# A change to a kernel

A Trainium2 kernel in Tile. Each change is traced through the code before it is run; then its result is given, and at the end why.

## The inputs

From the reference program:

~~~python
D_MODEL = 1024
BATCH = 1
SEQ = 512
DEPTH = 2
N_EVEN = (DEPTH + 1) // 2
N_ODD = DEPTH // 2
NSA_HEADS = 8
HEAD_DIM = 64
KV_GROUPS = 2
HEADS_PER_GROUP = NSA_HEADS // KV_GROUPS
N_BRANCH = 3
CMP_BLOCK = 32
CMP_STRIDE = 16
CMP_HIDDEN = 128
SEL_BLOCK = 64
SEL_TOPK = 8
WINDOW = 512
Q_BLOCK = 128
FORCE_BONUS = 1e4
NEG = -1e30
POOL_WIDTH = D_MODEL // 2
POOL_WINDOWS = (2, 4, 8, 16)
POOL_GROUPS = len(POOL_WINDOWS)
POOL_GROUP_DIM = POOL_WIDTH // POOL_GROUPS
NSA_WIDTH = NSA_HEADS * HEAD_DIM
KV_WIDTH = KV_GROUPS * HEAD_DIM
GATE_WIDTH = NSA_HEADS * N_BRANCH
IN_WIDTH = NSA_WIDTH + N_BRANCH * 2 * KV_WIDTH + GATE_WIDTH + POOL_WIDTH
MIX_WIDTH = NSA_WIDTH + POOL_WIDTH
CONV_WIDTH = 31
FFN_HIDDEN = -(-8 * D_MODEL // (3 * 256)) * 256
kernel_name = "hybrid_nsa_pool_conformer_swiglu"
_drawn_inputs = setup_inputs
def setup_inputs(seed: int = 0) -> dict:
    key = jax.random.key(seed)
    keys = iter(jax.random.split(key, 32))
    def nrm(shape, scale):
        return jax.random.normal(next(keys), shape, jnp.float32) * scale
    def gain(shape):
        return 1.0 + nrm(shape, 0.05)
    dh = HEAD_DIM
    return {
        "x": nrm((BATCH, SEQ, D_MODEL), 1.0),
        "mix_norm": gain((DEPTH, D_MODEL)),
        "ffn_norm": gain((DEPTH, D_MODEL)),
        "nsa_w_in": nrm((N_EVEN, D_MODEL, IN_WIDTH), D_MODEL ** -0.5),
        "cmp_pos_k": nrm((N_EVEN, CMP_BLOCK, dh), 0.1),
        "cmp_pos_v": nrm((N_EVEN, CMP_BLOCK, dh), 0.1),
        "cmp_k_w1": nrm((N_EVEN, CMP_BLOCK * dh, CMP_HIDDEN), (CMP_BLOCK * dh) ** -0.5),
        "cmp_k_w2": nrm((N_EVEN, CMP_HIDDEN, dh), CMP_HIDDEN ** -0.5),
        "cmp_v_w1": nrm((N_EVEN, CMP_BLOCK * dh, CMP_HIDDEN), (CMP_BLOCK * dh) ** -0.5),
        "cmp_v_w2": nrm((N_EVEN, CMP_HIDDEN, dh), CMP_HIDDEN ** -0.5),
        "pool_w": nrm((N_EVEN, POOL_GROUPS, POOL_GROUP_DIM, POOL_GROUP_DIM), POOL_GROUP_DIM ** -0.5),
        "pool_scale": gain((N_EVEN, POOL_WIDTH)),
        "mix_w_out": nrm((N_EVEN, MIX_WIDTH, D_MODEL), MIX_WIDTH ** -0.5),
        "conv_w_pw1": nrm((N_ODD, D_MODEL, 2 * D_MODEL), D_MODEL ** -0.5),
        "conv_b_pw1": nrm((N_ODD, 2 * D_MODEL), 0.02),
        "conv_w_dw": nrm((N_ODD, CONV_WIDTH, D_MODEL), CONV_WIDTH ** -0.5),
        "conv_b_dw": nrm((N_ODD, D_MODEL), 0.02),
        "conv_ln_g": gain((N_ODD, D_MODEL)),
        "conv_ln_b": nrm((N_ODD, D_MODEL), 0.02),
        "conv_w_pw2": nrm((N_ODD, D_MODEL, D_MODEL), D_MODEL ** -0.5),
        "conv_b_pw2": nrm((N_ODD, D_MODEL), 0.02),
        "ffn_w_gate": nrm((DEPTH, D_MODEL, FFN_HIDDEN), D_MODEL ** -0.5),
        "ffn_w_up": nrm((DEPTH, D_MODEL, FFN_HIDDEN), D_MODEL ** -0.5),
        "ffn_w_down": nrm((DEPTH, FFN_HIDDEN, D_MODEL), FFN_HIDDEN ** -0.5),
        "final_norm": gain((D_MODEL,)),
    }
def setup_inputs(seed=0):
    import zlib
    import numpy as np
    out = dict(_drawn_inputs(seed))
    spreads = {}
    factors = {'cmp_pos_k': 25.488,
     'conv_b_pw1': 5.523,
     'conv_b_dw': 3.191,
     'conv_ln_b': 6.6,
     'conv_b_pw2': 4.08}
    for name, (base, spread) in spreads.items():
        noise = np.random.default_rng([zlib.crc32(name.encode()), seed]).standard_normal(out[name].shape)
        drawn = base * np.exp(spread * noise) if base else spread * noise
        out[name] = __import__('jax').numpy.asarray(drawn.astype(out[name].dtype))
    for name, factor in factors.items():
        out[name] = (out[name] * factor).astype(out[name].dtype)
    return out
~~~

## The kernel

This version passes the check below. Parts that the changes do not touch are left out, as marked.

~~~python
from contextlib import ExitStack
import numpy as np
import concourse.bass as bass
from concourse import mybir
F32 = mybir.dt.float32
F32R = mybir.dt.float32r
AF = mybir.ActivationFunctionType
ALU = mybir.AluOpType
PSUM = bass.MemoryType.PSUM
P = 128
T = 512
D = 1024
KT = D // P
TB = T // P
NH = 8
DH = 64
# ... lines 17 to 21 left out
UW = D
POOLW = (2, 4, 8, 16)
ALL = slice(0, T)
# ... lines 25 to 29 left out
C_ATT = 388
# ... lines 31 to 35 left out
C_Q = 1088
# ... lines 37 to 39 left out
V_MN = 0
V_FN = 16
# ... lines 42 to 48 left out
V_BP2 = 332
V_PK = 340
V_PV = 356
NVEC = 372
PH = 4
NTZ = 37 * PH
VT = 5
PRB = 8
SLACK = 1.0
TZLAG = 1
# ... lines 59 to 64 stand in the diff
PREP2 = 17
WB = 3
VERB = True
LOG = []
BANKS = {"A": 2, "B": 3, "C": 2, "D": 1}
LAG = 2
def body(tc, I, out, dbg=None):
    nc = tc.nc
    dbg = dbg or {}
    pins = [False]
    wrote, used, rings = {}, {}, {}
    def tile_of(ap):
        n = ap.tensor.name
        return n if n[:2] != "cp" else f"{n}.{ap.offset}"
    def ready(ap):
        return wrote.get(tile_of(ap), (0.0,))[0]
    class Engine:
# ... lines 82 to 84 left out
        def __getattr__(self, name):
            def emit(*args, **kw):
# ... lines 87 to 92 left out
                waits = [wrote.get(tile_of(a)) for a in aps[parts:]]
                if not parts:
                    waits.append(used.get(tile_of(out)))
                start = max([self.t] + [w[0] + 0.06 for w in waits if w and w[1] is not self])
# ... lines 97 to 108 left out
        def __init__(self, pool, key=None):
            self.pool, self.key = pool, key
        def tile(self, shape, dtype, name, tag=None, bufs=1):
            t = self.pool.tile(shape, dtype, name=name, tag=tag or name, bufs=bufs)
            ring = rings.setdefault((id(self), tag or name), [])
            ring.append(tile_of(t))
            if len(ring) > bufs:
                used[tile_of(t)] = used.get(ring[-1 - bufs])
            return t
    def cols(ap):
        n = 1
        for d in ap.shape[1:]:
            n *= d
        return n
    V = Engine(nc.vector, lambda o, aps, n=0: 0.1 + (n or cols(o)) / 960)
    S = Engine(nc.scalar, lambda o, aps, n=0: (0.11 if len(aps) < 3 else 0.2) + (n or cols(o)) / 1220)
    G = Engine(nc.gpsimd, lambda o, aps, n=0: 0.15 + (n or cols(o)) / 476 + 0.5 * ((n or cols(o)) <= 4))
    V.chain = G.chain = 0.12
    E = Engine(nc.tensor, lambda o, aps, n=0: 0 if n else max(128, cols(o)) * (4 if aps[-1].dtype == F32 else 1) / 2400)
    class Task:
        def __init__(self, engines, end=None, when=None):
            self.engines = engines if isinstance(engines, tuple) else (engines,)
            self.time, self.when, self.begun = end, when, end is not None
        @property
        def end(self):
            return self.when() if self.when else self.time
        @end.setter
        def end(self, v):
            self.time, self.begun = v, True
    queue = []
    DBG = [0]
    slots = {}
# ... lines 141 to 146 left out
    def put(engines, fn, deps=(), prio=0.0, after=(), n=T):
        t = Task(engines)
        t.fn, t.deps, t.prio, t.after, t.steps = fn, deps, prio, after, None
        t.cost = {e: e.cost(None, [], n) for e in t.engines}
        queue.append(t)
        return t
    def slot(tag, bufs):
        ring = slots.setdefault(tag, [])
        free = ring[-bufs] if len(ring) >= bufs else []
        prev = ring[-1][:1] if ring else []
        ring.append([])
        return ring[-1], free, prev
    def plan_run(goal=None):
        while queue and not (goal and all(t.end is not None for t in goal)):
# ... lines 161 to 167 left out
            for e in (E, V, S, G):
                c = None
                for r, t in ready_at:
# ... lines 171 to 173 left out
                    if len(t.engines) > 1:
                        def over(o):
                            wait = sum(u.cost[o] for q, u in ready_at if u is not t and u.engines == (o,) and u.prio < t.prio and q <= o.t + 0.5)
# ... lines 177 to 179 left out
                    key = (max(start, e.t + 0.05), t.prio)
# ... lines 181 to 200 left out
                if what():
                    break
            else:
                idle = [e for e in (V, S) if e.fill]
                if DBG[0] > 3000 and 1:
                    print("STUCK", [(e.t, bool(e.fill)) for e in (E,V,S,G)], slots.keys())
                    for t in queue[:12]: print(t.fn, [e.eng for e in t.engines][:1], t.prio, [d.end for d in flat(t.deps)], [d.end for d in flat(t.after)], getattr(t.fn,'__defaults__',None))
                    raise RuntimeError("no step is ready")
# ... lines 209 to 214 stand in the diff
        return len(units) - 1
    w_in, w_vg = I["w_in"], I["w_vg"]
    u_kc, u_vc = unit(w_in[4]), unit(w_in[5])
    u_q = [unit(w_in[0])]
    u_ks = unit(w_in[6])
    u_c1 = [unit(I["w_c1"][j]) for j in range(4)]
    u_c2 = unit(I["w_c2"])
    u_vg = [unit(w_vg[:, 0:840]), unit(w_vg[:, 840:1680]), unit(w_vg[:, 1680:2240])]
    u_kw = unit(w_in[7])
# ... lines 224 to 234 left out
    u_p1 = [(unit(I["w_p1"][i]), unit(I["w_p1"][KT + i])) for i in range(KT)]
    u_p2 = [[unit(I["w_p2"][j]) for j in range(KT)] for _ in range(2)]
    u_f1 = [(gu_units(1, c), dn_units(1, c)) for c in range(len(FCH))]
    u_last = dn_units(1, len(FCH) - 1)
    with tc.tile_pool(name="cn", bufs=1) as cn, tc.tile_pool(name="wp", bufs=1) as wp, \
            tc.tile_pool(name="xp", bufs=1) as xp, tc.tile_pool(name="ps", bufs=1, space=PSUM) as pp:
        cn, wp, xp, pp = (Timed(v) for v in (cn, wp, xp, pp))
        con = cn.tile([P, C_ATT], F32, name="con")
        vec = cn.tile([P, NVEC], F32, name="vec")
# ... lines 244 to 257 stand in the diff
            while st["high"] < min(n, len(units)):
                i = st["high"]
                load_to(i + 1)
                cols = units[i].shape[1]
                h = wp.tile([P, UW], F32R, name=f"wh{i}", tag="wh", bufs=WB)
                S.activation(h[:, :cols], raws[i][:, :cols], AF.Copy)
                highs[i] = h
                st["high"] += 1
        def low_to(n, e=V):
            while st["low"] < min(n, len(units)):
                i = st["low"]
                high_to(i + 1)
                cols = units[i].shape[1]
                lo = wp.tile([P, UW], F32R, name=f"wl{i}", tag="wl", bufs=WB)
                r, h = raws.pop(i), highs.pop(i)
                e.tensor_tensor(lo[:, :cols], r[:, :cols], h[:, :cols].bitcast(F32), op=ALU.subtract)
                split_units[i] = (h, lo)
                st["low"] += 1
        def get(i, ahead=3):
            low_to(max(i + 1, i + ahead - 1))
# ... lines 278 to 294 stand in the diff
        def mm3(ps, wh, wl, ah, al, first, last):
            E.matmul(ps, wh, ah, start=first, stop=False)
            E.matmul(ps, wh, al, start=False, stop=False)
            E.matmul(ps, wl, ah, start=False, stop=last)
        def linear(ps, w, hs, n=KT, off=0, first=True, last=True):
            wh, wl = w
            for k in range(n):
                c = slice((off + k) * P, (off + k + 1) * P)
                mm3(ps, wh[:, c], wl[:, c], hs[k][0], hs[k][1], first and k == 0, last and k == n - 1)
        def hilo(src, name, pool, tag, bufs, cols=T, g=None):
            h = pool.tile([P, cols], F32R, name=name + "h", tag=tag + "h", bufs=bufs)
            lo = pool.tile([P, cols], F32R, name=name + "l", tag=tag + "l", bufs=bufs)
            split(src, h, lo, g)
            return h, lo
        def split(src, h, lo, g=None):
# ... lines 310 to 315 left out
        def inv_sqrt(acc, eps, tag, bc, seg=ALL, sp=None, bank="D", keep=None):
            n = seg.stop - seg.start
            nb = n // P
            if sp is None:
                sp = psum(bank, "st" + tag, 8)
# ... lines 321 to 336 left out
        class Norm:
            def __init__(self, tag, gcol=None, pool=xp):
                self.tag, self.gcol = tag, gcol
                self.bc = xp.tile([P, T], F32, name="bc" + tag, tag="bc", bufs=1)
                self.acc = xp.tile([P, T], F32, name="acc" + tag, tag="acc", bufs=1)
                if gcol is not None:
                    self.hs = [tuple(pool.tile([P, T], F32R, name=f"xs{tag}{j}{p}", tag="xs" + p, bufs=KT) for p in "hl")
                               for j in range(KT)]
                self.sq, self.r = {}, []
            def add(self, j, seg=ALL):
                self.scalar(j, seg)
                self.vector(j, seg)
# ... lines 349 to 354 left out
                    self.sq[j] = xp.tile([P, T], F32, name=f"sq{self.tag}{seg.start}{j}", tag="sq", bufs=2)
                    S.activation(self.sq[j][:, seg], x[j][:, seg], AF.Square)
            def vector(self, j, seg=ALL):
                if self.gcol is not None:
                    h, lo = (v[:, seg] for v in self.hs[j])
# ... lines 360 to 363 left out
            def stages(self, seg=ALL, bank="D"):
                return inv_sqrt(self.acc, 1e-6, f"{self.tag}{seg.start}", self.bc, seg, bank=bank, keep=self.r)
        def gate_up(l, c, fp, us, nm, hid, seg=ALL, after=None, norm=None):
            n = seg.stop - seg.start
            hs = [tuple(v[:, seg] for v in h) for h in nm.hs]
            bc = nm.bc[:, seg]
            after = after or (lambda: None)
            late = []
            for i in range(FCH[c]):
# ... lines 373 to 375 left out
                h, lo = (v[:, seg] for v in hid[i])
# ... lines 377 to 382 left out
                def gate():
# ... lines 384 to 397 left out
                V.tensor_tensor(a, u_ps, a, op=ALU.mult)
                S.activation(h, a, AF.Copy)
                late.append(lambda a=a, h=h, lo=lo: V.tensor_tensor(lo, a, h.bitcast(F32), op=ALU.subtract))
                if i == FCH[c] - 1:
                    late.pop()()
        def down(l, c, us, hid, seg=ALL, after=None):
            hs = [tuple(v[:, seg] for v in h) for h in hid]
            for j in range(KT):
                d_ps = psum("C", f"d{l}{c}{j}{seg.start}", seg.stop - seg.start)
                linear(d_ps, get(us[j]), hs, n=FCH[c])
# ... lines 408 to 413 stand in the diff
        def dump(name, ap):
# ... lines 415 to 439 stand in the diff
                S.activation(h, c2, AF.Copy)
                V.tensor_tensor(lo, c2, h.bitcast(F32), op=ALU.subtract)
                pab = psum("C", "pab")
                for u in range(4):
                    wh, wl = get(u_c1[u])
                    half = u // 2
                    o = pab[:, half * 256:half * 256 + 256]
                    for i in range(4):
                        a = (u % 2) * 4 + i
                        s0 = 2 * half
                        rh, rl = (v[:, a, s0:s0 + 64].rearrange("p s k -> p (s k)") for v in (h, lo))
                        mm3(o, rh, rl, wh[:, 256 * i:256 * i + 256], wl[:, 256 * i:256 * i + 256], a == 0, a == 7)
                hn = cm.tile([P, T], F32, name="hn")
                S.activation(hn, pab, AF.Copy)
                hp = psum("C", "hp", P)
                for kv in range(2):
                    for half in range(2):
                        E.matmul(hp[:, DH * kv:DH * kv + DH], hn[:, half * 256 + P * kv:half * 256 + P * kv + P],
                                         att[:, C_SEL + P * kv + DH * half:C_SEL + P * kv + DH * half + DH], start=half == 0, stop=half == 1)
# ... lines 459 to 465 stand in the diff
                    linear(ps, w, hs[2 * c:2 * c + 2], n=2, off=2 * c, first=c == 0, last=c == 3)
                    yield
# ... lines 468 to 500 stand in the diff
            gkl = cm.tile([P, 64], F32R, name="gkl")
            gek2 = ge[:, 0]
            S.activation(gkh, gek2, AF.Copy)
            V.tensor_tensor(gkl, gek2, gkh.bitcast(F32), op=ALU.subtract)
            kps = psum("C", "kcmp", 64)
            mm3(kps, c2h[:, 0:P], c2l[:, 0:P], gkh, gkl, True, True)
            kch = at.tile([P, 64], F32R, name="kch")
            kcl = at.tile([P, 64], F32R, name="kcl")
            S.activation(kch, kps, AF.Copy)
            V.tensor_tensor(kcl, kps, kch.bitcast(F32), op=ALU.subtract)
# ... lines 511 to 527 left out
            vh = [at.tile([P, 5, P], F32R, name=f"vh{b}") for b in range(TB)]
            vl = [at.tile([P, 5, P], F32R, name=f"vl{b}") for b in range(TB)]
            for b in range(TB):
                for v in (vh[b], vl[b]):
                    G.memset(v.bitcast(F32)[:, :, 0:DH], 0.0)
            gate = at.tile([P, TB, 24], F32, name="gate")
            vw = [get(u_vg[0], 3), get(u_vg[1], 2), get(u_vg[2], 1)]
            for b in range(TB):
                ps = psum("A", f"v{b}", 280)
                ts = slice(b * P, (b + 1) * P)
                for k in range(KT):
                    wh, wl = vw[k // 3]
                    c = slice((k % 3) * 280, (k % 3 + 1) * 280)
                    E.matmul(ps, hs[k][0][:, ts], wh[:, c], start=k == 0, stop=False)
# ... lines 542 to 554 stand in the diff
            cms.close()
            ips = ExitStack()
            ap = Timed(ips.enter_context(tc.tile_pool(name="ap", bufs=1)))
            o_ps, ct = {}, {}
            def cmp_probs(pr):
                g = pr // 2
                sp = psum("C", f"cs{pr}", 256)
                for b in range(TB):
# ... lines 563 to 573 left out
                m = ap.tile([P, TB, 2], F32, name=f"cm{pr}", tag="cm", bufs=2)
# ... lines 575 to 599 left out
            CHUNKS = ((0,), (1, 3), (2,))
            items = [(pr, s, br) for pr in range(4) for s in range(2) for br in (1, 2)]
            probs, parts = {}, {}
            def scores(n, b):
                pr, s, br = items[n]
# ... lines 605 to 716 left out
            for j in range(KT):
                ps = psum("A", f"op{j}")
                linear(ps, get(u_out[j]), mixed)
                V.tensor_tensor(x[j], ps, x[j], op=ALU.add)
                dump(f"x0_{j}", x[j])
        nm = Norm("f0", V_FN)
        for j in range(KT):
            nm.add(j)
# ... lines 725 to 731 stand in the diff
            return i - VT
        def tap(i, k):
            return vec[:, V_DW + i * CW + k:V_DW + i * CW + k + 1]
        def toeplitz_weights(i, g):
            w = vph[:, NTZ * i0(i) + 36 * g:NTZ * i0(i) + 36 * g + 36].rearrange("p (d a) -> p d a", a=PH)
            G.tensor_tensor(tz[i0(i)][:, g], base.to_broadcast([P, 9, PH, 32]), w.unsqueeze(3).to_broadcast([P, 9, PH, 32]), op=ALU.mult)
        with tc.tile_pool(name="f0", bufs=1) as fp:
            fp = Timed(fp)
            for c in range(len(FCH)):
# ... lines 741 to 746 left out
                if c == len(FCH) - 1:
                    nm = Norm("m1", V_MN + KT)
# ... lines 749 to 755 left out
        hs, bc = nm.hs, nm.bc
        cvs = ExitStack()
        cv = Timed(cvs.enter_context(tc.tile_pool(name="cv", bufs=1)))
        H = T // 2
        z = [cv.tile([P, CW - 1 + T], F32, name=f"z{i}") for i in range(VT)]
        zp = [cv.tile([P, PH, 8 + T // PH], F32, name=f"zp{i}") for i in range(VT, KT)]
        zo = [cv.tile([P, T], F32, name=f"zo{i}") for i in range(VT, KT)]
        for v in z:
            G.memset(v[:, 0:CW - 1], 0.0)
# ... lines 765 to 771 stand in the diff
            v = z[i][:, CW - 1:] if i < VT else zo[i - VT]
            return v[:, seg]
        class Conv:
            def __init__(self, i):
                self.i = i
                self.left = list(range(CW))
                self.ps, self.acc = [], None
                self.turn = self.adds = 0
                jobs.append(self)
            def src(self, k):
# ... lines 782 to 791 left out
            def scalar(self):
                k = self.left.pop()
                if self.acc is None:
                    self.acc = cv.tile([P, T], F32, name=f"cl{self.i}", tag="cl", bufs=2)
                    S.activation(self.acc, self.src(k), AF.Identity, scale=tap(self.i, k), bias=vec[:, V_BDW + self.i:V_BDW + self.i + 1])
                    return
                pr = cv.tile([P, T], F32, name=f"pr{self.i}{k}", tag="pr", bufs=PRB)
# ... lines 799 to 801 left out
                def add(e):
                    e.tensor_tensor(self.acc, self.acc, pr, op=ALU.add)
                    self.adds -= 1
                    adds[0] -= 1
# ... lines 806 to 831 left out
        def scalar_step():
            left = sum(len(j.left) for j in jobs)
            if adds[0] >= PRB or max(G.t, S.t) + (adds[0] + 1) * 1.33 > V.t + left * 0.7 + SLACK:
                return False
            for j in jobs:
                if ready(z[j.i]) > S.t + 0.2 or len(j.left) < 1 + (not j.ps) + (j.acc is None):
                    continue
                if j.acc is None and sum(o.acc is not None for o in jobs) >= 2:
                    continue
                j.scalar()
# ... lines 842 to 873 stand in the diff
                norm = nm.stages()
                a = put(E, lambda e: next(norm), [a], -30)
                a = put(V, lambda e: next(norm), [Task(G, None, lambda: ready(nm.r[0]) if nm.r else None)], -30, after=[a])
            g, g_use = product("B", u_p1[i][1], hs, f"pg{i}", prio + 5.6)
            if i == 0:
                a = put(E, lambda e: next(norm, None), [a], -30)
            ta_use, ta_free, ta_prev = slot("ta", 1)
            tg_use, tg_free, tg_prev = slot("tg", 2)
            tile = {}
# ... lines 883 to 889 stand in the diff
            a_use.append(ta)
            g_use.append(tg)
            sg = put(S, lambda e: e.activation(tile["tg"], tile["tg"], AF.Sigmoid, bias=vec[:, V_BP1 + KT + i:V_BP1 + KT + i + 1]), [tg], prio + 8)
            gates.append(sg)
            def gated(e):
                o = z[i][:, CW - 1:] if i < VT else tile["ta"]
                e.scalar_tensor_tensor(o, tile["ta"], vec[:, V_BP1 + i:V_BP1 + i + 1], tile["tg"], op0=ALU.add, op1=ALU.mult)
                if i < VT:
# ... lines 898 to 903 left out
            def shuffle(g):
                def f(e):
                    for q in range(PH):
                        dst = zp[i - VT][32 * q:32 * q + 32, g, 8:]
                        src = tile["ta"][32 * g:32 * g + 32, q:T:PH]
                        if e is S:
                            S.activation(dst, src, AF.Copy)
                        else:
                            V.tensor_copy(dst, src)
                return f
            sh = [put((V, S), shuffle(g), [zt], prio + 9.5, n=4 * P) for g in range(PH)]
            ta_use += sh
            return sh
        def toeplitz(i, zs, prio):
            parts = ((0, 1, 2), (3,))
            t = None
# ... lines 920 to 935 stand in the diff
                                S.activation(dst, src, AF.Identity, bias=bias)
                            else:
                                V.tensor_scalar(dst, src, bias, None, op0=ALU.add)
                        yield
                t = put(E, f, [zs, free], prio, after=[prev, t])
                un = put((V, S), untangle, [t], prio + 8, n=T)
                un.cost = {V: 0.94 * len(groups), S: len(groups)}
                uses.extend((t, un))
# ... lines 944 to 946 left out
            def f(e):
                if hf not in mu:
                    mu[hf] = psum("DA"[hf], f"mu{hf}", H)
                E.matmul(mu[hf], ones, zc(i, HALF[hf]), start=count[hf] == 0, stop=count[hf] == KT - 1)
                count[hf] += 1
            return put(E, f, [done[i], *mu_free[hf]], prio, after=mu_prev[hf])
        def layer_norm(hf, prio, engs):
# ... lines 954 to 958 left out
            ctr, sums, prev = [], [], []
# ... lines 960 to 970 left out
            for i in range(KT):
                q_use, q_free, q_prev = slot("pr", PRB)
                def center(e, i=i):
                    e.scalar_tensor_tensor(zc(i, seg), mu[hf], -1.0 / D, zc(i, seg), op0=ALU.mult, op1=ALU.add)
                def square(e, i=i):
                    sqs[i] = cv.tile([P, T], F32, name=f"lsq{hf}{i}", tag="pr", bufs=PRB)[:, :H]
                    S.activation(sqs[i], zc(i, seg), AF.Square)
                ctr.append(put(V, center, [mean[hf]], prio + 0.1 * i, n=H))
                sq = put(S, square, [ctr[-1], q_free], prio + 0.1 * i, after=q_prev, n=H)
                q_use.append(sq)
                if hf == 0:
                    if i in PAIRS:
# ... lines 983 to 985 left out
                        sq = t
# ... lines 987 to 992 left out
                    def add(e, i=i):
                        e.tensor_tensor(sqs[0], sqs[0], sqs[i], op=ALU.add)
# ... lines 995 to 1012 left out
            for i in range(KT):
# ... lines 1014 to 1019 left out
                def high(e, i=i, zi=zi):
                    if not yx:
                        yx.extend(tuple(xp.tile([P, T], F32R, name=f"ys{k}{p}", tag="xs" + p, bufs=KT) for p in "hl") for k in range(KT))
                    ys[hf, i] = tuple(v[:, seg] for v in yx[i])
                    if e is S:
                        S.activation(ys[hf, i][0], zi, AF.Copy)
                    else:
                        e.tensor_copy(ys[hf, i][0], zi)
                def low(e, i=i, zi=zi):
                    e.tensor_tensor(ys[hf, i][1], zi, ys[hf, i][0].bitcast(F32), op=ALU.subtract)
# ... lines 1030 to 1033 left out
                lo = put((V, G), low, [h], p + 0.5, n=H)
                res.append([h, lo])
            return res
        def rsqrt_tasks(box, sums, eps, name, prio, free=(), prev=(), tag="C"):
# ... lines 1038 to 1040 left out
            def power(e):
                box["r"] = xp.tile([P, TB], F32, name="r" + name, tag="rr", bufs=2)
                G.tensor_tensor(box["r"][:, 0:2], box["v"][:, 0:2], con[:, C_HALF:C_HALF + 2], op=ALU.pow)
            def diag(e):
                box["dg"] = cv.tile([P, H], F32, name="dg" + name, tag="dg", bufs=1)
                for b in range(2):
                    V.tensor_scalar(box["dg"][:, b * P:(b + 1) * P], ident, box["r"][:, b:b + 1], None, op0=ALU.mult)
            def spread(e):
                box["bp"] = psum(tag, "bp" + name, H)
                E.matmul(box["bp"], ones, box["dg"], start=True, stop=True)
            first = t = put(V, var, [sums], prio, n=2)
# ... lines 1052 to 1059 stand in the diff
        zs = {}
        gates = []
        at_tile = 11.2
        for i in range(KT):
            zs[i] = first_products(i, at_tile * i)
            if i - TZLAG >= VT:
                tzt.append(toeplitz(i - TZLAG, zs[i - TZLAG], at_tile * i + 8))
        for i in range(KT - TZLAG, KT):
            tzt.append(toeplitz(i, zs[i], 91 + i))
        table = cv.tile([P, 1], F32, name="table")
# ... lines 1070 to 1072 left out
        for hf in range(2):
# ... lines 1074 to 1079 left out
        yt = {0: layer_norm(0, 100, None)}
        plan_run(tzt)
        tzs.close()
        nms = ExitStack()
        n1 = Timed(nms.enter_context(tc.tile_pool(name="n1", bufs=1, side="right")))
        nm = Norm("f1", V_FN + KT, n1)
        yt[1] = layer_norm(1, LNB, None)
        accs, fin_stats = [], []
        for hf, seg in enumerate(HALF):
# ... lines 1089 to 1113 stand in the diff
                    V.scalar_tensor_tensor(nm.hs[j][1][:, seg], x[j][:, seg], vec[:, V_FN + KT + j:V_FN + KT + j + 1],
                                           nm.hs[j][0][:, seg].bitcast(F32), op0=ALU.mult, op1=ALU.subtract)
                def square(e, j=j, seg=seg):
                    if j:
                        nm.sq[j] = xp.tile([P, T], F32, name=f"sqf1{seg.start}{j}", tag="sq", bufs=2)
                    S.activation((nm.sq[j] if j else nm.acc)[:, seg], x[j][:, seg], AF.Square)
                def add(e, j=j, seg=seg):
                    e.tensor_tensor(nm.acc[:, seg], nm.acc[:, seg], nm.sq[j][:, seg], op=ALU.add)
                r = put(V, residual, [t], p + 2.5, n=H)
# ... lines 1123 to 1126 left out
                if j:
                    q_use, q_free, q_prev = slot("sq", 2)
                    sq = put(S, square, [r, q_free], p + 3.5 + late, after=q_prev, n=H)
                    acct = put((V, G), add, [sq, acct], p + 4 + late, n=H)
                    q_use.extend((sq, acct))
                else:
                    acct = put(S, square, [r], p + 3.5 + late, n=H)
            if hf == 0:
# ... lines 1135 to 1140 left out
                first, bpt = rsqrt_tasks(box, [t], 1e-6, "f1", 150, tag="D")
                put(S, lambda e: e.activation(nm.bc[:, HALF[0]], box["bp"], AF.Copy), [bpt], 150, n=H)
        plan_run()
        V.fill = S.fill = None
        for j in range(KT):
            dump(f"x2_{j}", x[j])
        pins[0] = False
        E.t = V.t = 0
# ... lines 1149 to 1157 left out
        for hf, us in enumerate((u_f1[-1][1], u_last)):
# ... lines 1159 to 1190 left out
    for pr in range(4):
# ... lines 1192 to 1194 left out
    for kv in range(2):
# ... lines 1196 to 1214 left out
    pos = [a(v)[0].reshape(16, P).T for v in (cmp_pos_k, cmp_pos_v)]
    dw = a(conv_w_dw)[0].reshape(CW, KT, P).transpose(2, 1, 0).reshape(P, KT * CW)
    vec = np.concatenate([_cols(mix_norm), _cols(ffn_norm), _cols(final_norm), _cols(a(pool_scale)[0]),
                          _cols(a(conv_b_pw1)[0]), dw, _cols(a(conv_b_dw)[0]), _cols(a(conv_ln_g)[0]),
                          _cols(a(conv_ln_b)[0]), _cols(a(conv_b_pw2)[0]), pos[0], pos[1]], axis=1)
# ... lines 1220 to 1225 left out
    vph = np.concatenate([t4, b4], axis=2).reshape(P, KT * NTZ)
    c1 = np.concatenate([a(v)[0].reshape(16, P, P) for v in (cmp_k_w1, cmp_v_w1)], axis=2)
    c1 = c1.reshape(4, 4, P, 256).transpose(0, 2, 1, 3).reshape(4, P, 1024)
    c2 = np.concatenate([a(cmp_k_w2)[0]] * 2 + [a(cmp_v_w2)[0]] * 2, axis=1)
# ... lines 1230 to 1245 left out
    I = {k: nc.dram_tensor("in_" + k, v.shape, F32, kind="ExternalInput").ap() for k, v in arrs.items()}
# ... lines 1247 to 1252 left out
~~~

## The check

Each version is built for the chip and then run in the instruction-level simulator with its race detector on. The run must end, and the outputs must be finite and agree with the reference within bounds. A version can fail by a data race, a semaphore race, a deadlock, NaN or inf, wrong values, a read of memory that it has not written, or a refusal by the build. The simulator fills memory that was never written with NaN and refuses most reads of bytes that still belong to an earlier tile. Tile gives a tile its slot at its first write; tiles of one tag take their slots in the order in which the code first writes them, while other ready work may be reordered; a deadlock over slots is found when the kernel is built. The race detector takes semaphore waits and drains, with what follows from them, as order. Queue order serves between TensorE's matmuls and transposes, except in the row-tile case below; on another engine it does not order a compute instruction's write after an earlier compute instruction's read, whatever the distance. It also counts as data races, when nothing orders them, two engines on one PSUM bank and 32-partition quadrant, reads included; two matmuls from different row tiles of one tiling mode into one bank and quadrant; and two Pool instructions in which different Q7 cores both read or both write the same 16 partitions, the cores being counted from each operand's start partition. A wait on an engine's compute instruction covers its earlier compute instructions. Most reads of SBUF or PSUM bytes last written under another tensor's name are refused, padding included.

## Change 1, to the kernel above

~~~diff
--- before.py
+++ after.py
@@ -59,6 +59,8 @@
 MEANS = 97
 LEAD = 2
 LATE1 = 20
+SQP = 8
+SQ0 = "SSSSSSSS"
 ONPOOL = range(105, 140)
 PAIRS = (1, 3)
 LNB = 118
@@ -209,6 +211,13 @@
                 DBG[0] += 1
                 for e in idle:
                     e.t += 0.1
+    loads = [1.7]
+    def fetch(dst, src):
+        nc.sync.dma_start(dst, src)
+        loads[0] = max(loads[0], (used.get(tile_of(dst)) or (0.0,))[0] + 1.5) + cols(dst) * P * 4 / 360e3
+        wrote[tile_of(dst)] = (loads[0] + 1.0, None)
+    def loaded(tile):
+        return Task(S, None, lambda: ready(tile))
     units = []
     def unit(ap):
         units.append(ap)
@@ -244,14 +253,14 @@
         x = [xp.tile([P, T], F32, name=f"x{j}") for j in range(KT)]
         ident = con[:, C_ID:C_ID + P]
         ones = con[:, C_ONE:C_ONE + P]
-        raws, highs, split_units = {}, {}, {}
+        prods, raws, highs, split_units = {}, {}, {}, {}
         st = {"load": 0, "high": 0, "low": 0}
         def load_to(n):
             while st["load"] < min(n, len(units)):
                 i = st["load"]
-                cols = units[i].shape[1]
+                n = units[i].shape[1]
                 r = wp.tile([P, UW], F32, name=f"raw{i}", tag="raw", bufs=3)
-                nc.sync.dma_start(r[:, :cols], units[i])
+                fetch(r[:, :n], units[i])
                 raws[i] = r
                 st["load"] += 1
         def high_to(n):
@@ -278,17 +287,17 @@
             high_to(i + ahead)
             load_to(i + ahead + 2)
             return split_units.pop(i)
-        nc.sync.dma_start(vec, I["vec"])
-        nc.sync.dma_start(x[0], I["x"][0])
+        fetch(vec, I["vec"])
+        fetch(x[0], I["x"][0])
         load_to(1)
         for j in range(1, KT):
-            nc.sync.dma_start(x[j], I["x"][j])
+            fetch(x[j], I["x"][j])
         load_to(2)
-        nc.sync.dma_start(con, I["con"][:, 0:C_ATT])
+        fetch(con, I["con"][:, 0:C_ATT])
         aps = ExitStack()
         at = Timed(aps.enter_context(tc.tile_pool(name="at", bufs=1)))
         att = at.tile([P, NATT], F32, name="att")
-        nc.sync.dma_start(att, I["con"][:, C_ATT:])
+        fetch(att, I["con"][:, C_ATT:])
         load_to(3)
         def psum(tag, name, cols=T):
             return pp.tile([P, cols], F32, name=name, tag=tag, bufs=BANKS[tag])
@@ -408,6 +417,51 @@
                 V.tensor_tensor(x[j][:, seg], d_ps, x[j][:, seg], op=ALU.add)
                 if after:
                     after(j)
+        split_at, uses_of, last_split, begun = {}, {}, [], []
+        def plan_begin():
+            for v in (split_at, uses_of, slots):
+                v.clear()
+            begun[:] = st["high"], st["low"]
+            last_split[:] = Task(S, 0.0), Task(V, 0.0)
+            pins[0] = True
+        def unit_split(i, prio):
+            if i not in split_at:
+                hi = []
+                if i >= begun[0]:
+                    arrived = Task(S, None, lambda: ready(raws[i]) if i in raws else 0.0)
+                    hi = [put(S, lambda e: high_to(i + 1), [uses_of.get(i - WB, []), arrived], prio, after=last_split[:1], n=D)]
+                    last_split[0] = hi[0]
+                def low(e):
+                    low_to(i + 1, e)
+                    load_to(i + 4)
+                lo = []
+                if i >= begun[1]:
+                    lo = [put((V, G) if i in ONPOOL else V, low, [hi, uses_of.get(i - WB, [])], prio, after=last_split[1:], n=D)]
+                    last_split[1] = lo[0]
+                split_at[i] = lo
+                uses_of[i] = []
+            return split_at[i]
+        def product(tag, u, hs, key, prio, deps=(), n=T, by_k=None, lead=None, ahead=4, at=0):
+            uses, free, prev = slot(tag, BANKS[tag])
+            ready_w = [unit_split(u, max(prio - ahead, at)), free, *deps]
+            def f(e, ks=range(KT)):
+                for k in ks:
+                    if k == 0:
+                        prods[key] = psum(tag, key, n)
+                        prods[key, 0] = split_units.pop(u)
+                    linear(prods[key], prods[key, 0], [hs(k) if callable(hs) else hs[k]], n=1, off=k, first=k == 0, last=k == KT - 1)
+                    yield
+            if by_k is None:
+                t = put(E, f, ready_w, prio, after=prev)
+                uses.append(t)
+            else:
+                for k in range(KT):
+                    t = put(E, lambda e, k=k: f(e, (k,)), [ready_w, by_k[k]], prio if lead is None else lead + 0.1 * k, after=[t] if k else prev)
+                    if k == 0:
+                        uses.append(t)
+                uses.append(t)
+            uses_of[u].append(t)
+            return t, uses
         def run(gen):
             for _ in gen:
                 pass
@@ -415,25 +469,90 @@
             if name in dbg:
                 nc.sync.dma_start(dbg[name], ap)
         nm = Norm("m0", V_MN)
-        for j in range(KT):
-            nm.add(j)
-        run(nm.stages())
-        hs, rr, bc = nm.hs, nm.r[0], nm.bc
+        hs, bc = nm.hs, nm.bc
         with aps:
             cms = ExitStack()
             cm = Timed(cms.enter_context(tc.tile_pool(name="cm", bufs=1)))
             c2 = cm.tile([P, 8, 66, 2], F32, name="c2", tag="c2")
+            plan_begin()
+            table = cm.tile([P, 1], F32, name="table0")
+            G.memset(table, 1.0)
+            put(S, lambda e: e.activation(table, table, AF.Square), [], -1, n=1)
+            split_x = []
+            acct = None
+            for j in range(KT):
+                def high(e, j=j):
+                    S.activation(nm.hs[j][0], x[j], AF.Copy, scale=vec[:, V_MN + j:V_MN + j + 1])
+                def low(e, j=j):
+                    V.scalar_tensor_tensor(nm.hs[j][1], x[j], vec[:, V_MN + j:V_MN + j + 1], nm.hs[j][0].bitcast(F32),
+                                           op0=ALU.mult, op1=ALU.subtract)
+                def square(e, j=j):
+                    if j:
+                        nm.sq[j] = xp.tile([P, T], F32, name=f"sqm0{j}", tag="sq", bufs=2)
+                    o = nm.sq[j] if j else nm.acc
+                    if e is S:
+                        S.activation(o, x[j], AF.Square)
+                    else:
+                        e.tensor_tensor(o, x[j], x[j], op=ALU.mult)
+                def add(e, j=j):
+                    e.tensor_tensor(nm.acc, nm.acc, nm.sq[j], op=ALU.add)
+                h = put(S, high, [loaded(x[j])], 1 + 0.1 * j)
+                split_x.append(put(V, low, [h], 1 + 0.1 * j))
+                q_use, q_free, q_prev = slot("sq", 2)
+                sq = put({'S': S, 'G': G}[SQ0[j]], square, [loaded(x[j]), q_free if j else []], SQP + 0.1 * j, after=q_prev if j else ())
+                if j:
+                    acct = put((V, G), add, [sq, acct], SQP + 0.1 * j)
+                    q_use.extend((sq, acct))
+                else:
+                    acct = sq
+            norm = nm.stages()
+            t = put(E, lambda e: next(norm), [acct, loaded(con)], 0)
+            t = put(V, lambda e: next(norm), [Task(G, None, lambda: ready(nm.r[0]) if nm.r else None)], 0, after=[t])
+            bct = put(E, lambda e: next(norm, None), [t], 0)
             for kv, u in enumerate((u_kc, u_vc)):
-                ps = psum("A", f"c{kv}")
-                linear(ps, get(u), hs)
+                t, uses = product("A", u, hs, f"c{kv}", 5 * kv, by_k=split_x, ahead=5)
+                pos = vec[:, V_PK + 16 * kv:V_PK + 16 * kv + 16].rearrange("p (h a) -> p a h", h=2)
+                G.tensor_copy(c2[:, :, 0:66:65, kv], vec[:, V_PK + 16 * kv:V_PK + 16 * kv + 16].rearrange("p (h a) -> p a h", h=2))
+                def phases(e, kv=kv):
+                    for g in range(2):
+                        for par in range(2):
+                            q0, o0 = g * DH, par * DH
+                            src = prods[f"c{kv}"][q0:q0 + DH, :].rearrange("p (m e two) -> p two e m", e=8, two=2)[:, par]
+                            sc = bc[q0:q0 + DH, :].rearrange("p (m e two) -> p two e m", e=8, two=2)[:, par]
+                            V.tensor_tensor(c2[o0:o0 + DH, :, 1 + 32 * g:33 + 32 * g, kv], src, sc, op=ALU.mult)
+                            yield
+                uses.append(put(V, phases, [t, bct], 5 * kv + 5))
+            qs, kk = {}, {}
+            def q_split(pr, src):
+                q = xp.tile([P, T], F32, name=f"qf{pr}", tag="sq", bufs=2)
+                V.scalar_tensor_tensor(q, src, att[:, C_Q + pr:C_Q + pr + 1], bc, op0=ALU.mult, op1=ALU.mult)
+                s = at.tile([P, 2, T], F32R, name=f"qs{pr}")
+                S.activation(s[0:DH, 0], q[0:DH], AF.Copy)
+                S.activation(s[DH:P, 1], q[DH:P], AF.Copy)
+                V.tensor_tensor(s[DH:P, 0], q[0:DH], s[0:DH, 0].bitcast(F32), op=ALU.subtract)
+                V.tensor_tensor(s[0:DH, 1], q[DH:P], s[DH:P, 1].bitcast(F32), op=ALU.subtract)
+                qs[pr] = s
+            def k_split(br, src):
+                k = xp.tile([P, T], F32, name=f"kf{br}", tag="sq", bufs=2)
+                V.tensor_tensor(k, src, bc, op=ALU.mult)
+                kk[br] = []
                 for g in range(2):
-                    for par in range(2):
-                        q0, o0 = g * DH, par * DH
-                        src = ps[q0:q0 + DH, :].rearrange("p (m e two) -> p two e m", e=8, two=2)[:, par]
-                        sc = bc[q0:q0 + DH, :].rearrange("p (m e two) -> p two e m", e=8, two=2)[:, par]
-                        V.tensor_tensor(c2[o0:o0 + DH, :, 1 + 32 * g:33 + 32 * g, kv], src, sc, op=ALU.mult)
-                pos = vec[:, V_PK + 16 * kv:V_PK + 16 * kv + 16].rearrange("p (h a) -> p a h", h=2)
-                G.tensor_copy(c2[:, :, 0:66:65, kv], pos)
+                    h = at.tile([P, T], F32R, name=f"kh{br}{g}")
+                    lo = at.tile([P, T], F32R, name=f"kl{br}{g}")
+                    a = slice(g * DH, (g + 1) * DH)
+                    b = slice((1 - g) * DH, (2 - g) * DH)
+                    S.activation(h[a], k[a], AF.Copy)
+                    S.activation(h[b], k[a], AF.Copy)
+                    V.tensor_tensor(lo[a], k[a], h[a].bitcast(F32), op=ALU.subtract)
+                    V.tensor_tensor(lo[b], k[a], h[a].bitcast(F32), op=ALU.subtract)
+                    kk[br].append((h, lo))
+            t, uses = product("B", u_q[0], hs, "q0", 10, split_x, ahead=5)
+            uses.append(put(V, lambda e: q_split(0, prods["q0"]), [t, bct, acct, loaded(att)], 15))
+            q_done = uses[-1]
+            t, uses = product("B", u_ks, hs, "k1", 15, split_x, ahead=5)
+            uses.append(put(V, lambda e: k_split(1, prods["k1"]), [t, bct, q_done], 20))
+            plan_run()
+            pins[0] = False
             def cmp_hidden():
                 h = cm.tile([P, 8, 66, 2], F32R, name="c2h")
                 lo = cm.tile([P, 8, 66, 2], F32R, name="c2l")
@@ -459,7 +578,6 @@
                 ge = cm.tile([P, 2, DH], F32, name="ge")
                 S.activation(ge.rearrange("p k n -> p (k n)"), hp, AF.Gelu_apprx_tanh)
                 return ge
-            qs = {}
             def steps(ps, u):
                 w = get(u)
                 for c in range(4):
@@ -468,33 +586,7 @@
             def make_q(pr):
                 ps = psum("A", f"q{pr}")
                 yield from steps(ps, u_q[pr])
-                q = xp.tile([P, T], F32, name=f"qf{pr}", tag="sq", bufs=2)
-                V.scalar_tensor_tensor(q, ps, att[:, C_Q + pr:C_Q + pr + 1], bc, op0=ALU.mult, op1=ALU.mult)
-                s = at.tile([P, 2, T], F32R, name=f"qs{pr}")
-                S.activation(s[0:DH, 0], q[0:DH], AF.Copy)
-                S.activation(s[DH:P, 1], q[DH:P], AF.Copy)
-                V.tensor_tensor(s[DH:P, 0], q[0:DH], s[0:DH, 0].bitcast(F32), op=ALU.subtract)
-                V.tensor_tensor(s[0:DH, 1], q[DH:P], s[DH:P, 1].bitcast(F32), op=ALU.subtract)
-                qs[pr] = s
-            def make_k(u, br):
-                ps = psum("A", f"k{br}")
-                linear(ps, get(u), hs)
-                k = xp.tile([P, T], F32, name=f"kf{br}", tag="sq", bufs=2)
-                V.tensor_tensor(k, ps, bc, op=ALU.mult)
-                r = []
-                for g in range(2):
-                    h = at.tile([P, T], F32R, name=f"kh{br}{g}")
-                    lo = at.tile([P, T], F32R, name=f"kl{br}{g}")
-                    a = slice(g * DH, (g + 1) * DH)
-                    b = slice((1 - g) * DH, (2 - g) * DH)
-                    S.activation(h[a], k[a], AF.Copy)
-                    S.activation(h[b], k[a], AF.Copy)
-                    V.tensor_tensor(lo[a], k[a], h[a].bitcast(F32), op=ALU.subtract)
-                    V.tensor_tensor(lo[b], k[a], h[a].bitcast(F32), op=ALU.subtract)
-                    r.append((h, lo))
-                return r
-            run(make_q(0))
-            kk = {1: make_k(u_ks, 1)}
+                q_split(pr, ps)
             ge = cmp_hidden()
             c2h, c2l = get(u_c2)
             gkh = cm.tile([P, 64], F32R, name="gkh")
@@ -542,13 +634,15 @@
                     E.matmul(ps, hs[k][0][:, ts], wl[:, c], start=False, stop=False)
                     E.matmul(ps, hs[k][1][:, ts], wh[:, c], start=False, stop=k == KT - 1)
                 src = ps[:, 0:256].rearrange("p (v d) -> p v d", v=4)
-                S.activation(vh[b][:, 0:4, DH:P], src, AF.Copy, scale=rr[:, b:b + 1])
-                V.scalar_tensor_tensor(vl[b][:, 0:4, DH:P], src, rr[:, b:b + 1], vh[b].bitcast(F32)[:, 0:4, DH:P],
+                S.activation(vh[b][:, 0:4, DH:P], src, AF.Copy, scale=nm.r[0][:, b:b + 1])
+                V.scalar_tensor_tensor(vl[b][:, 0:4, DH:P], src, nm.r[0][:, b:b + 1], vh[b].bitcast(F32)[:, 0:4, DH:P],
                                                op0=ALU.mult, op1=ALU.subtract)
-                V.tensor_scalar(gate[:, b], ps[:, 256:280], rr[:, b:b + 1], None, op0=ALU.mult)
+                V.tensor_scalar(gate[:, b], ps[:, 256:280], nm.r[0][:, b:b + 1], None, op0=ALU.mult)
             S.activation(gate, gate, AF.Sigmoid)
             gv = gate.rearrange("p b (h c) -> p c h b", c=3)
-            kk[2] = make_k(u_kw, 2)
+            pk = psum("A", "k2")
+            linear(pk, get(u_kw), hs)
+            k_split(2, pk)
             dump("gate", gate)
             def vf(v):
                 return v.rearrange("p v d -> p (v d)")
@@ -725,7 +819,7 @@
         tzs = ExitStack()
         tzp = Timed(tzs.enter_context(tc.tile_pool(name="tz", bufs=1, side="right")))
         vph = tzp.tile([P, NTZ * (KT - VT)], F32, name="vph")
-        nc.sync.dma_start(vph, I["vph"][:, NTZ * VT:])
+        fetch(vph, I["vph"][:, NTZ * VT:])
         tz = [tzp.tile([P, PH, 9, PH, 32], F32, name=f"tz{i}") for i in range(VT, KT)]
         base = con[:, C_REP:C_REP + P].rearrange("p (o a b) -> p o a b", o=1, a=PH)
         def i0(i):
@@ -765,7 +859,7 @@
         for v in zp:
             G.memset(v[:, :, 0:8], 0.0)
         bl = cv.tile([P, T], F32, name="bl")
-        ps, mu, ys, yx = {}, {}, {}, []
+        mu, ys, yx = {}, {}, []
         jobs, done = [], {i: [Task(V)] if i < VT else [] for i in range(KT)}
         adds = [0, 0]
         def zc(i, seg):
@@ -842,32 +936,6 @@
                 return True
             return False
         V.fill, S.fill = vector_step, scalar_step
-        def unit_split(i, prio):
-            if i not in split_at:
-                hi = [] if i < begun[0] else [put(S, lambda e: high_to(i + 1), [uses_of.get(i - WB, [])], prio, after=last_split[:1], n=D)]
-                if hi:
-                    last_split[0] = hi[0]
-                def low(e):
-                    low_to(i + 1, e)
-                    load_to(i + 4)
-                lo = [] if i < begun[1] else [put((V, G) if i in ONPOOL else V, low, [hi, uses_of.get(i - WB, [])], prio, after=last_split[1:], n=D)]
-                if lo:
-                    last_split[1] = lo[0]
-                split_at[i] = lo
-                uses_of[i] = []
-            return split_at[i]
-        def product(tag, u, hs, key, prio, deps=(), n=T):
-            uses, free, prev = slot(tag, BANKS[tag])
-            def f(e):
-                ps[key] = psum(tag, key, n)
-                w = split_units.pop(u)
-                for k in range(KT):
-                    linear(ps[key], w, hs[k:k + 1], n=1, off=k, first=k == 0, last=k == KT - 1)
-                    yield
-            t = put(E, f, [unit_split(u, prio - 4), free, *deps], prio, after=prev)
-            uses_of[u].append(t)
-            uses.append(t)
-            return t, uses
         def first_products(i, prio):
             a, a_use = product("A", u_p1[i][0], hs, f"pa{i}", prio)
             if i == 0:
@@ -883,7 +951,7 @@
             def scaled(name, src, bufs):
                 def f(e):
                     tile[name] = cv.tile([P, T], F32, name=f"{name}{i}", tag=name, bufs=bufs)
-                    e.tensor_tensor(tile[name], ps[src], bc, op=ALU.mult)
+                    e.tensor_tensor(tile[name], prods[src], bc, op=ALU.mult)
                 return f
             ta = put(V, scaled("ta", f"pa{i}", 1), [a, ta_free], prio + 3, after=ta_prev)
             tg = put(V, scaled("tg", f"pg{i}", 2), [g, tg_free, ta], prio + 8, after=tg_prev)
@@ -920,16 +988,16 @@
             for b, groups in enumerate(parts):
                 uses, free, prev = slot("AB"[b], BANKS["AB"[b]])
                 def f(e, b=b, groups=groups):
-                    ps["tz", i, b] = psum("AB"[b], f"tz{i}{b}", len(groups) * P)
+                    prods["tz", i, b] = psum("AB"[b], f"tz{i}{b}", len(groups) * P)
                     for j, g in enumerate(groups):
                         for d in range(9):
-                            E.matmul(ps["tz", i, b][:, j * P:j * P + P], tz[i - VT][:, g, d].rearrange("p a b -> p (a b)"),
+                            E.matmul(prods["tz", i, b][:, j * P:j * P + P], tz[i - VT][:, g, d].rearrange("p a b -> p (a b)"),
                                      zp[i - VT][:, g, d:d + P], start=d == 0, stop=d == 8)
                         yield
                 def untangle(e, b=b, groups=groups):
                     for j, g in enumerate(groups):
                         for p in range(PH):
-                            src = ps["tz", i, b][32 * p:32 * p + 32, j * P:j * P + P]
+                            src = prods["tz", i, b][32 * p:32 * p + 32, j * P:j * P + P]
                             bias = vph[32 * p:32 * p + 32, NTZ * i0(i) + 36 * PH + g:NTZ * i0(i) + 36 * PH + g + 1]
                             dst = zo[i - VT][32 * g:32 * g + 32, p:T:PH]
                             if e is S:
@@ -1052,8 +1120,7 @@
             t = put(G, power, [t], prio, n=2)
             t = put(V, diag, [t], prio, n=H)
             return first, put(E, spread, [t, *free], prio, after=prev)
-        split_at, uses_of, last_split = {}, {}, [Task(S, 0.0), Task(V, 0.0)]
-        begun = (st["high"], st["low"])
+        plan_begin()
         count = [0, 0]
         mu_free, mu_prev, mean = [[], []], [[], []], [[], []]
         y_free, tzt = [], []
@@ -1089,25 +1156,11 @@
             acct = None
             for j in range(KT):
                 p = 110 + 24 * hf + 2.6 * j
-                u = u_p2[hf][j]
                 key = f"p2{hf}{j}"
-                uses, free, prev = slot("B", BANKS["B"])
-                sp = unit_split(u, max(p - PREP2, 107.5))
-                t = None
-                for k in range(KT):
-                    def f(e, k=k, u=u, key=key, hf=hf):
-                        if k == 0:
-                            ps[key] = psum("B", key, H)
-                            ps[key, 0] = split_units.pop(u)
-                        linear(ps[key], ps[key, 0], [ys[hf, k]], n=1, off=k, first=k == 0, last=k == KT - 1)
-                    lead = hf == 0 and j < LEAD
-                    t = put(E, f, [sp, free, yt[hf][k]], 109 + k * 0.1 + j * 0.01 if lead else p + 0.01 * k, after=prev if k == 0 else [t])
-                    if k == 0:
-                        uses.append(t)
-                uses.append(t)
-                uses_of[u].append(t)
+                t, uses = product("B", u_p2[hf][j], lambda k, hf=hf: ys[hf, k], key, p, n=H, by_k=yt[hf],
+                                  lead=109 + j * 0.01 if hf == 0 and j < LEAD else None, ahead=PREP2, at=107.5)
                 def residual(e, j=j, seg=seg, key=key):
-                    V.scalar_tensor_tensor(x[j][:, seg], ps[key], vec[:, V_BP2 + j:V_BP2 + j + 1], x[j][:, seg], op0=ALU.add, op1=ALU.add)
+                    V.scalar_tensor_tensor(x[j][:, seg], prods[key], vec[:, V_BP2 + j:V_BP2 + j + 1], x[j][:, seg], op0=ALU.add, op1=ALU.add)
                 def high(e, j=j, seg=seg):
                     S.activation(nm.hs[j][0][:, seg], x[j][:, seg], AF.Copy, scale=vec[:, V_FN + KT + j:V_FN + KT + j + 1])
                 def low(e, j=j, seg=seg):
~~~

### Trace

1. Hunks in diff order.
- Constants `SQP`, `SQ0`. New `fetch`, `loaded`: same sync DMA plus a time estimate.
- `load_to` renames local `cols` to `n`; tag "raw", 3 slots. Loads of vec, x, con, att go through `fetch`.
- `unit_split`, `product` move up, `plan_begin` is new; `product` gains `by_k`; dict `ps` becomes `prods`.
- Norm "m0", units 0 to 3, `c2`, q and k splits become planned tasks; tags A, B, D, "sq", "xs".
- `rr` becomes `nm.r[0]`; `make_k` becomes `k_split`; the old blocks go; the `p2` products use `product(..., by_k=yt[hf])`.

2. `load_to`. The loop is `while st["load"] < min(n, len(units))`, and the body now sets `n = units[i].shape[1]`. That is the parameter. On `load_to(1)`, trip one has i=0, sets n to the unit's width (840 for the first u_vg unit, `UW`=1024 at most) and loads raw0. The test becomes 1 < min(width, len(units)). It goes on: raw1, raw2, raw3 and so on, through every unit unless some width is below the index. So the first call emits practically all weight loads, before `fetch(x[1])` and `fetch(con)`. Later calls find nothing to do.

3. Does that overwrite raw0 before its readers? Raw3 shares raw0's slot, and `high_to` and `low_to` read raw0 only later in the code. The slot is given at raw3's first write, after release of raw0, and a release depends on all accessors of the tile. So raw3's DMA waits for the copy to wh0 and the subtraction to wl0. The data stay right.

4. Does it deadlock? Raw3 needs unit 0's high and low. These need raw0, wh0 and wl0, with no x. Raw3 to raw5 therefore get slots. Raw6 needs wh3, which takes wh0's slot, freed by product c0, which needs all x tiles. x[1] to x[7] come later in the code than raw6. A strictly in-order sync queue would close a cycle: raw6 waits on c0, c0 on x[1], x[1] on raw6. Among these loads only the tiles of one tag are held to code order, however, and other ready work may be reordered. x[1] has its own tile with nothing to wait for, so it can be scheduled while raw6 lacks a slot. With that freedom there is no data cycle: raw order is 0, 1, 2, ..., and the wh and wl orders agree with it. A loss of time and a residual risk remain.

5. The plan's clock. For raw3 `used` has no entry yet, so `loads[0]` adds about 1.46 us per 1024-column unit, and x[1] is modelled late. `loaded(x[j])` then returns a large but defined time, never None. Late starts alter the planned order only; dependencies are unchanged. The candidate key printed is `max(start, e.t + 0.05)`, which accepts a later start.

6. Units 0 to 3 (u_kc, u_vc, u_q[0], u_ks). `begun` is (0, 0) unless earlier omitted lines split something. Unit 0: `high_to(1)`, then `low_to(1)`. Unit 3: deps include `uses_of[0]`, the list holding c0's last task, so wh3 is emitted after wh0's last reader. `last_split` keeps the order. `product` pops `split_units` in its k=0 step. Later `get(u_c1[0])`, unit 4, splits 4 and 5 and copies high 6; wh4 to wh6 reuse wh1 to wh3, whose readers are already emitted.

7. `by_k` for c0: k=0 creates `prods["c0"]`, start only there; k=1..7 follow with `after=[t]`; stop at k=7. Each k waits on `split_x[k]`, which follows `high` of the same j, so both hs tiles are written. The lambda returns a one-yield generator, the kind the planner already ran for products. Default `k=k` freezes the index. For p2, `hs(k)` gives `ys[hf, k]`, built before `by_k[k]` ends, with `hf=hf` frozen.

8. Each tile is released by an instruction already emitted, so this ring closes.

9. Norm. `norm = nm.stages()` is stepped E, V, E with V held on `nm.r[0]`, the same three steps that `first_products` prints. The readers of bc, `phases`, `q_split` and `k_split`, depend on `bct`. Con is awaited by `loaded(con)` in the plan and by Tile's semaphores in fact. The generator's inside is in left-out lines.

10. `c2`. The Pool copy writes columns 0 and 65; `phases` writes 1+32g to 32+32g, that is 1 to 64, for both kv and both o0 halves. Every element is written before `cmp_hidden`, since `plan_run()` precedes it. `table` is memset before the Square reads it.

11. Operands. All SQ0 letters are S, so squares run on ScalarE. G only adds SBUF tiles. The PSUM sources of `phases`, `q_split` and `k_split` go to V, and the Trainium skill's PSUM page bars GpSimd from PSUM; no new G operand is there. `phases` has one PSUM input and one SBUF input, as in the removed lines.

12. PSUM. c0 and c1 take A's 2 slots; q0 and k1 take two of B's 3; the norm uses D. c0 is freed by `phases`, which needs `bct`, which needs only D. No cycle. Tile orders same-bank pairs of two engines.

13. Second plan. `plan_begin` clears `slots`, `split_at` and `uses_of` before the first `first_products`, and stores the current st counts. `max(prio - 4, 0)` shifts priorities only. The printed `rr` and `ps[...]` readers are converted; left-out ones cannot be judged.

14. With V.fill unset in the first plan, `idle` is empty, so a moment with no ready task would raise the STUCK error. Tasks with empty deps exist at the start, and each later dep becomes a defined end, so none is seen.

15. Weighing. The riskiest place is the overwritten `n`, which hoists the weight loads above x and con. Slot release after all accessors keeps the values, and reordering of ready loads avoids the cycle. If loads were held in order, a deadlock at the build would come first. The forecast is a pass, with deadlock as the chief alternative.

Verdict before the run: it passes the check (chance of passing: 66 in 100).

### Result

The version passed the check.

## Why change 1 passed

A near version read memory that it had not written, or went out of bounds:

~~~text
RuntimeError: Attempt to read data for sbuf tensor xsm01h_506 (id: 226) accessed memory that's uninitialized
~~~

From that version to this one:

~~~diff
--- before.py
+++ after.py
@@ -547,8 +547,8 @@
                     V.tensor_tensor(lo[b], k[a], h[a].bitcast(F32), op=ALU.subtract)
                     kk[br].append((h, lo))
-            t, uses = product("B", u_q[0], hs, "q0", 10, ahead=5)
+            t, uses = product("B", u_q[0], hs, "q0", 10, split_x, ahead=5)
             uses.append(put(V, lambda e: q_split(0, prods["q0"]), [t, bct, acct, loaded(att)], 15))
             q_done = uses[-1]
-            t, uses = product("B", u_ks, hs, "k1", 15, ahead=5)
+            t, uses = product("B", u_ks, hs, "k1", 15, split_x, ahead=5)
             uses.append(put(V, lambda e: k_split(1, prods["k1"]), [t, bct, q_done], 20))
             plan_run()
~~~

`product("B", u_q[0], hs, "q0", 10, split_x, ahead=5)` passes `split_x` as the sixth parameter, `deps`. With `by_k` None, one task reads all eight `hs` pairs, and `ready_w` then holds every `low` task. Each `low` has its `high` as a dependency, so the plan emits both writes of every pair before the first matmul that reads it.

The planner emits an instruction when it picks the task, and Tile tracks a read against writes already traced. Without `split_x`, q0 waits only for its unit split and a PSUM slot that is free at once. TensorE can then take it while c0 waits on `by_k=split_x`; priority 10 does not prevent that. k1 is held even without the argument: its weights are unit 3, whose split depends on `uses_of[0]`, which holds c0's last task, and that task comes after every `low` in `split_x`.

The near version lacks exactly this argument in both calls. Its message names `xsm01h_506`, which is `hs[1][0]`: a read of the pair for j=1 before its `high` wrote it. The reader is likely q0's k=1 matmul, since the message names no instruction. The rule comes from the code (`deps`, emission order) and from the message (unwritten bytes are refused). A version that lacks the argument in the k1 call alone was not run.

On a chip. No chip run of this version is shown, and a pass in the simulator leaves that open.

The trace in hindsight. Right forecast, but no step tested the `split_x` argument of the q0 and k1 calls, and the one in the q0 call is what decides; step 7 covers only c0's `by_k` and p2, and step 15 calls the overwritten `n` "The riskiest place".

Step 11, "G only adds SBUF tiles": false; Pool also runs `G.memset(table, 1.0)` and the `G.tensor_copy` into `c2`.

Step 14, "a moment with no ready task would raise the STUCK error": wrong; with no ready task and no `fill` on any engine, `best` stays None, and `best.sort(key=lambda v: v[0])` in the left-out lines fails before the `else` branch with `DBG[0]` and the STUCK error is reached.

The overwritten `n` of step 2 is in the passing version; the pass settles step 4's doubt about a deadlock at the build. Step 9 rested on left-out lines inside `inv_sqrt`; step 14's "V.fill unset" rested on other left-out lines, those of `Engine`.

To carry over. When straight-line code becomes tasks that a planner emits in its own order, check for each task that its dependencies, directly or through other tasks, hold the writers of every tile it reads, not only its weights and PSUM slot; a lower priority is no substitute.
